# A change to a kernel

A Trainium2 kernel in Tile for eight cores. Each change is traced through the code before it is run; then its result is given, and at the end why.

## The inputs

From the reference program:

~~~python
D_MODEL = 1024
BATCH = 1
SEQ = 512
DEPTH = 2
N_A_LAYERS = DEPTH // 2
N_B_LAYERS = DEPTH - N_A_LAYERS
D_SSM = D_MODEL
SSM_GROUP = 16
N_GROUPS = D_SSM // SSM_GROUP
STATE = 64
N_HEADS = 16
HEAD_DIM = 64
D_ATT = N_HEADS * HEAD_DIM
D_FF = 2816
CONV_W = 3
Q_BLOCK = 128
EPS = 1e-6
DT_MIN = 1e-3
DT_MAX = 1e-1
kernel_name = "yoco_s5_stickbreaking_convffn"
_drawn_inputs = setup_float32
def setup_float32(seed: int = 0) -> dict:
    key = jax.random.key(0)
    ks = jax.random.split(key, 24)
    f32 = jnp.float32
    nrm = lambda k, shape, s: jax.random.normal(k, shape, f32) * s
    n_idx = jnp.arange(STATE, dtype=f32)
    return {
        "x": jax.random.normal(ks[0], (BATCH, SEQ, D_MODEL), f32),
        "norm_mix": 1.0 + nrm(ks[1], (DEPTH, D_MODEL), 0.02),
        "norm_ffn": 1.0 + nrm(ks[2], (DEPTH, D_MODEL), 0.02),
        "norm_kv": 1.0 + nrm(ks[3], (D_MODEL,), 0.02),
        "norm_final": 1.0 + nrm(ks[4], (D_MODEL,), 0.02),
        "ssm_w_in": nrm(ks[5], (N_A_LAYERS, D_MODEL, D_SSM), D_MODEL ** -0.5),
        "ssm_a_re": -0.5 * jnp.exp(nrm(ks[6], (N_A_LAYERS, N_GROUPS, STATE), 0.05)),
        "ssm_a_im": math.pi * n_idx + nrm(ks[7], (N_A_LAYERS, N_GROUPS, STATE), 0.01),
        "ssm_log_dt": jax.random.uniform(ks[8], (N_A_LAYERS, N_GROUPS), f32,
                                         minval=math.log(DT_MIN), maxval=math.log(DT_MAX)),
        "ssm_b_re": nrm(ks[9], (N_A_LAYERS, N_GROUPS, STATE, SSM_GROUP), (2 * SSM_GROUP) ** -0.5),
        "ssm_b_im": nrm(ks[10], (N_A_LAYERS, N_GROUPS, STATE, SSM_GROUP), (2 * SSM_GROUP) ** -0.5),
        "ssm_c_re": nrm(ks[11], (N_A_LAYERS, N_GROUPS, SSM_GROUP, STATE), (2 * STATE) ** -0.5),
        "ssm_c_im": nrm(ks[12], (N_A_LAYERS, N_GROUPS, SSM_GROUP, STATE), (2 * STATE) ** -0.5),
        "ssm_d": nrm(ks[13], (N_A_LAYERS, N_GROUPS, SSM_GROUP), 1.0),
        "ssm_w_glu": nrm(ks[14], (N_A_LAYERS, D_SSM, 2 * D_MODEL), D_SSM ** -0.5),
        "kv_w": nrm(ks[15], (D_MODEL, 2 * D_ATT), D_MODEL ** -0.5),
        "attn_w_q": nrm(ks[16], (N_B_LAYERS, D_MODEL, D_ATT), D_MODEL ** -0.5),
        "attn_w_o": nrm(ks[17], (N_B_LAYERS, D_ATT, D_MODEL), D_ATT ** -0.5),
        "ffn_w_up": nrm(ks[18], (DEPTH, D_MODEL, 2 * D_FF), D_MODEL ** -0.5),
        "ffn_conv_w": nrm(ks[19], (DEPTH, CONV_W, 1, D_FF), CONV_W ** -0.5),
        "ffn_conv_b": nrm(ks[20], (DEPTH, D_FF), 0.01),
        "ffn_w_down": nrm(ks[21], (DEPTH, D_FF, D_MODEL), D_FF ** -0.5),
    }
def setup_float32(seed=0):
    import zlib
    import numpy as np
    out = dict(_drawn_inputs(seed))
    spreads = {}
    factors = {'norm_mix': 5.397,
     'norm_ffn': 2.792,
     'norm_kv': 5.365,
     'norm_final': 2.871,
     'ssm_a_re': 8.0,
     'ssm_b_re': 3.203,
     'ssm_b_im': 3.168,
     'ssm_c_re': 3.215,
     'ssm_c_im': 3.161,
     'ffn_conv_b': 8.0}
    for name, (base, spread) in spreads.items():
        noise = np.random.default_rng([zlib.crc32(name.encode()), seed]).standard_normal(out[name].shape)
        drawn = base * np.exp(spread * noise) if base else spread * noise
        out[name] = __import__('jax').numpy.asarray(drawn.astype(out[name].dtype))
    for name, factor in factors.items():
        out[name] = (out[name] * factor).astype(out[name].dtype)
    return out
def setup_inputs():
    return {k: jnp.asarray(v).astype(jnp.bfloat16) for k, v in setup_float32(0).items()}
~~~

## The kernel

This version passes the check below. Parts that the changes do not touch are left out, as marked.

~~~python
import math
from contextlib import ExitStack
import numpy as np
import concourse.bass as bass
from concourse import mybir
G8 = [list(range(8))]
ACT = mybir.ActivationFunctionType
ALU = mybir.AluOpType
BF = mybir.dt.bfloat16
F32 = mybir.dt.float32
HF = mybir.dt.float16
AX8 = ("core_a", "core_b", "hbm")
TWO_PI = 6.2831845
MAGIC = 12582912.0
def input_shard_spec():
    return {
        "ssm_w_in": (None, None, AX8),
        "ssm_a_re": (None, AX8, None),
        "ssm_a_im": (None, AX8, None),
        "ssm_log_dt": (None, AX8),
        "ssm_b_re": (None, AX8, None, None),
        "ssm_b_im": (None, AX8, None, None),
        "ssm_c_re": (None, AX8, None, None),
        "ssm_c_im": (None, AX8, None, None),
        "ssm_d": (None, AX8, None),
        "attn_w_q": (None, None, AX8),
        "ffn_conv_w": (None, None, None, AX8),
        "ffn_conv_b": (None, AX8),
        "ffn_w_down": (None, AX8, None),
    }
def _consts():
    p = np.arange(128)
    ident = np.eye(128)
    bmask = (p[:, None] // 16 == p[None, :] // 16).astype(np.float32)
    tri = -(p[:, None] >= p[None, :]).astype(np.float32)
    ones = -np.ones((128, 128), np.float32)
    cm = (p[:, None] < p[None, :]).astype(np.float32)
    bm = np.where(cm > 0, 0.0, -60000.0)
    perm = np.zeros((128, 128))
    perm[p[:64] + 64, p[:64]] = 1
    perm[p[:64], p[:64] + 64] = -1
    tj = (p[:, None] == 32 * (p[None, :] % 4) + p[None, :] // 4).astype(np.float32)
    sel4 = (p[:, None] // 4 == p[None, :] // 4).astype(np.float32)
    b16 = np.concatenate([ident, bmask, perm, tri, ones, cm, bm, tj], 1)
    b16 = b16.astype(np.float16)
    sel32 = (p[:, None] % 32 == p[None, :] % 32).astype(np.float32)
    kv = np.tile(np.arange(9)[None, :], (128, 1))
    cv = np.tile((8 * np.arange(64))[None, :], (128, 1))
    sgn = np.where(p < 64, 1.0, -1.0)[:, None]
    even = ((p // 16) % 2 == 0).astype(np.float32)[:, None]
    hpi = np.full((128, 1), math.pi / 2)
    mhalf = np.full((128, 1), -0.5)
    f32 = np.concatenate([kv, cv, sgn, -sgn, even, 1 - even, hpi, mhalf, ident[:, 0:64], sel32, sel4], 1)
    return b16, f32.astype(np.float32)
def kernel(tc, ins, outs):
    nc = tc.nc
    out = outs[0]
    b16_np, f32_np = _consts()
    b16_d = nc.inline_tensor(b16_np, name="cst_b16")
    f32_d = nc.inline_tensor(f32_np, name="cst_f32")
    NF = f32_np.shape[1]
    pid = nc.sync.partition_id()
    with tc.sbuf_pool(name="sb", bufs=1) as sb:
        def T(shape, dt, name, tag=None, bufs=1):
            if tag is None:
                return sb.tile(shape, dt, name=name)
            return sb.tile(shape, dt, name=name, tag=tag, bufs=bufs)
        ET = mybir.EngineType
        cur = [None, None]
        stack = ExitStack()
        def scratch(name, engines=()):
            stack.close()
            if name:
                cur[0] = stack.enter_context(tc.sbuf_pool(name=name, bufs=1, reuse_waits="tile"))
                cur[1] = stack.enter_context(tc.psum_pool(name="p" + name, bufs=1, reuse_waits="tile"))
                stack.enter_context(tc.manual_schedule(engines=set(engines)))
        scratch("sc1", (ET.Pool, ET.SP, ET.PE, ET.DVE, ET.Activation))
        def S(shape, dt, name, tag=None, bufs=1):
            if tag is None:
                return cur[0].tile(shape, dt, name=name)
            return cur[0].tile(shape, dt, name=name, tag=tag, bufs=bufs)
        def PS(tag, shape=(128, 512), dt=F32, bufs=None):
            return cur[1].tile(list(shape), dt, name=tag, tag=tag, bufs=bufs or {"mm": 6, "acc": 2, "tr": 2, "b4": 1}[tag])
        V, A, P, TE, SY = nc.vector, nc.scalar, nc.gpsimd, nc.tensor, nc.sync
        cf = T([128, NF], F32, "cf")
        cb = T([128, 1024], HF, "cb")
        x0 = T([64, 1024], BF, "x0")
        ldt = T([128, 8], BF, "ldt")
        rowsA, rowsN, rowsB = T([16, 128], BF, "rowsA"), T([16, 128], BF, "rowsN"), T([8, 128], BF, "rowsB")
        bst = T([128, 2, 8, 16], BF, "bst")
        cnat = T([128, 192], BF, "cnat")
        win = T([128, 8, 128], BF, "win")
        dcol = T([128, 1], BF, "dcol")
        crow = T([8, 352], BF, "crow")
        wg = T([128, 8, 2, 128], BF, "wg")
        xtok, xT = T([128, 4, 128], BF, "xtok"), T([128, 512], BF, "xT")
        gcol, gcf = T([128, 1], BF, "gcol"), T([128, 1], F32, "gcf")
        wup = [T([128, 8, 2, 352], BF, f"wup{l}") for l in range(2)]
        wdn = [T([128, 3, 1024], BF, f"wdn{l}") for l in range(2)]
        wq = T([128, 8, 128], BF, "wq")
        wkv = T([128, 8, 2, 128], BF, "wkv")
        wo = T([128, 8, 1024], BF, "wo")
        gfin = T([128, 256], BF, "gfin")
        gnf = [T([128, 256], BF, f"gnf{l}") for l in range(2)]
        warm = T([128, 1], F32, "warm")
        V.memset(warm[:], 0.0)
        eps = T([128, 1], F32, "eps")
        V.memset(eps[:], 1e-6)
        onef = T([128, 1], F32, "onef")
        V.memset(onef[:], 1.0)
        CA = [S([128, 9, 4, 48], HF, f"CA{i}") for i in range(2)]
        mm_ = [S([128, 8, 64], HF, f"m{i}") for i in range(2)]
        rho = S([128, 8, 64], F32, "rho")
        V.memset(rho[:, :, 0:1], 0.0)
        for i in range(2):
            V.memset(CA[i][:, :, :, 16:32], 0.0)
            V.memset(mm_[i][:, :, 0:1], 0.0)
        A.dma_start(out=rowsA[0:8, :], in_=ins["ssm_a_re"][0].unsqueeze(1).to_broadcast([8, 2, 64]))
        A.dma_start(out=rowsA[8:16, :], in_=ins["ssm_a_im"][0].unsqueeze(1).to_broadcast([8, 2, 64]))
        A.dma_start(out=rowsN[:], in_=ins["norm_mix"].rearrange("l (k c) -> (l k) c", c=128))
        A.activation(warm[:], warm[:], ACT.Exp)
        P.dma_start(out=cb[:, 0:384], in_=b16_d[:, 0:384])
        P.dma_start(out=ldt[:], in_=ins["ssm_log_dt"][:, :].to_broadcast([128, 8]))
        for h in range(2):
            SY.dma_start(out=x0[32 * h:32 * h + 32, :], in_=ins["x"][0, bass.ds(pid * 32 + 256 * h, 32), :])
        P.dma_start(out=cf[:, 0:143], in_=f32_d[:, 0:143])
        bre = ins["ssm_b_re"][0].rearrange("g p h -> p g h")
        bim = ins["ssm_b_im"][0].rearrange("g p h -> p g h")
        P.dma_start(out=cnat[:, 0:64], in_=ins["ssm_c_re"][0].rearrange("g h p -> (g h) p"))
        P.dma_start(out=cnat[:, 64:128], in_=ins["ssm_c_im"][0].rearrange("g h p -> (g h) p"))
        bld = [(bst[0:64, 0], bre), (bst[64:128, 0], bim), (bst[0:64, 1], bim), (bst[64:128, 1], bre)]
        wsrc = ins["ssm_w_in"][0].rearrange("(k p) c -> p k c", p=128)
        for k in range(0, 8, 4):
            SY.dma_start(out=win[:, k:k + 4, :], in_=wsrc[:, k:k + 4, :])
            SY.dma_start(out=bld[k // 2][0], in_=bld[k // 2][1])
            SY.dma_start(out=bld[k // 2 + 1][0], in_=bld[k // 2 + 1][1])
        SY.dma_start(out=dcol[:], in_=ins["ssm_d"][0].rearrange("g h -> (g h)").unsqueeze(1))
        def after(d, gate):
            tc.add_manual_dep(d.ins, gate, mybir.DependencyInfo(mybir.DependencyClass.Sync, mybir.DependencyReason.DATA), reason="keeps the queue free for an exchange")
        def load_rest(gate):
            gsrc = ins["ssm_w_glu"][0].rearrange("(k p) c -> p k c", p=128)
            for v in (1, 0):
                for k in range(0, 8, 2):
                    d = SY.dma_start(out=wg[:, k:k + 2, v, :], in_=gsrc[:, k:k + 2, bass.ds(pid * 128 + 1024 * v, 128)])
                    if v and k == 0:
                        after(d, gate)
            SY.dma_start(out=xtok[:], in_=ins["x"][0].rearrange("(b p) c -> p b c", p=128)[:, :, bass.ds(pid * 128, 128)])
            def load_row(dst, src, eng=SY):
                for j in range(4):
                    eng.dma_start(out=dst[32 * j:32 * j + 32, :], in_=src[256 * j:256 * j + 256].unsqueeze(0).to_broadcast([32, 256]))
            def load_up(l, v, gate=None):
                src = ins["ffn_w_up"][l].rearrange("(k p) c -> p k c", p=128)
                for k, n in ((0, 2), (2, 1), (3, 2), (5, 1), (6, 2)):
                    d = SY.dma_start(out=wup[l][:, k:k + n, v, :], in_=src[:, k:k + n, bass.ds(pid * 352 + 2816 * v, 352)])
                    if gate is not None:
                        after(d, gate)
                        gate = None
            def load_down(l, gate=None):
                for i in range(3):
                    n = 128 if i < 2 else 96
                    for c in range(0, 1024, 512):
                        d = SY.dma_start(out=wdn[l][0:n, i, c:c + 512], in_=ins["ffn_w_down"][l, 128 * i:128 * i + n, c:c + 512])
                        if gate is not None:
                            after(d, gate)
                            gate = None
            load_up(0, 0)
            load_up(0, 1)
            SY.dma_start(out=gcol[:], in_=ins["norm_ffn"][0, bass.ds(pid * 128, 128)].unsqueeze(1))
            SY.dma_start(out=rowsB[0:8, :], in_=ins["norm_kv"].rearrange("(k c) -> k c", c=128))
            SY.dma_start(out=crow[0:6, :], in_=ins["ffn_conv_w"].rearrange("l t o c -> (l t o) c"))
            SY.dma_start(out=crow[6:8, :], in_=ins["ffn_conv_b"][:, :])
            def load_q(gate):
                kvs = ins["kv_w"].rearrange("(k p) c -> p k c", p=128)
                qsrc = ins["attn_w_q"][0].rearrange("(k p) c -> p k c", p=128)
                for k in range(0, 8, 2):
                    d = SY.dma_start(out=wq[:, k:k + 2, :], in_=qsrc[:, k:k + 2, :])
                    if k == 0:
                        after(d, gate)
                    SY.dma_start(out=wkv[:, k:k + 2, 0, :], in_=kvs[:, k:k + 2, bass.ds(pid * 128, 128)])
                    SY.dma_start(out=wkv[:, k:k + 2, 1, :], in_=kvs[:, k:k + 2, bass.ds(pid * 128 + 1024, 128)])
                SY.dma_start(out=cb[:, 384:1024], in_=b16_d[:, 384:1024])
                load_o(0, 5)
            def load_o(k0, k1, gate=None):
                for k in range(k0, k1):
                    for c in range(0, 1024, 512):
                        d = SY.dma_start(out=wo[:, k, c:c + 512], in_=ins["attn_w_o"][0, 128 * k:128 * k + 128, c:c + 512])
                        if gate is not None:
                            after(d, gate)
                            gate = None
            return load_row, load_up, load_down, load_q, load_o
        ident, bmask, perm, tri, mones, cmask, bneg, tjp = (cb[:, 128 * i:128 * i + 128] for i in range(8))
        kvec, cvec, sel32, sel4 = cf[:, 0:9], cf[:, 9:73], cf[:, 143:271], cf[:, 271:399]
        sgn, nsgn, mev, mod_, hpi, mhalf = (cf[:, 73 + i:74 + i] for i in range(6))
        def allgather(src, name, n, tag=None, dt=HF, stream=None):
            dst = S([128, 8, n], dt, name, tag, 3)
            with tc.collective(replica_groups=G8, shared_outs=[dst[:]], sems=1, stream=stream) as cc:
                inc = cc.remote_dma_broadcast_einops(dst[:], src, remote_sem=cc.sems[0], repeat="R p f -> S p R f")
                cc.wait_inc(cc.sems[0], inc, acquire=[dst[:]])
            return dst
        def alltoall(src, shape, pattern, name, sizes=None, tag=None, stream=None):
            dst = S(shape, HF, name, tag, 1)
            with tc.collective(replica_groups=G8, shared_outs=[dst[:]], sems=1, stream=stream) as cc:
                inc = cc.remote_dma_broadcast_einops(dst[:], src, remote_sem=cc.sems[0], rearrange=pattern, sizes=sizes)
                cc.wait_inc(cc.sems[0], inc, acquire=[dst[:]])
            return dst
        R, RN = T([128, 16], F32, "R"), T([128, 16], F32, "RN")
        pt = PS("tr")
        TE.matmul(pt[:, 0:16], rowsA[:, :], ident[0:16, 0:16], start=True, stop=True)
        V.tensor_copy(R[:], pt[:, 0:16])
        are, aim = R[:, 0:8], R[:, 8:16]
        g_nm0, g_nm1 = RN[:, 0:8], RN[:, 8:16]
        R2 = T([128, 8], F32, "R2")
        g_kv = R2[:, 0:8]
        cwt = T([128, 3, 8], F32, "cwt")
        def late_rows():
            pt = PS("tr")
            TE.matmul(pt[:, 0:8], rowsB[:, :], ident[0:8, 0:8], start=True, stop=True)
            V.tensor_copy(R2[:], pt[:, 0:8])
            pt = PS("tr")
            for i in range(3):
                n = 128 if i < 2 else 96
                TE.matmul(pt[0:n, 8 * i:8 * i + 8], crow[:, 128 * i:128 * i + n], ident[0:8, 0:8], start=True, stop=True, skip_group_check=True)
            V.tensor_copy(cwt[:, 0:2, :], pt[:, 0:16].rearrange("p (a b) -> p a b", a=2))
            V.tensor_copy(cwt[0:96, 2, :], pt[0:96, 16:24])
        def heat(n, tag="tr"):
            wt = PS(tag)
            for _ in range(n):
                TE.matmul(wt[:, 0:384], ident, cb[:, 0:384], start=True, stop=True)
# ... lines 229 to 251 left out
        def cos_sin(ang, shape, name, dt=F32):
            cs = S([shape[0], 2] + shape[1:], dt, "cs" + name)
            ab = S(shape, F32, "ab" + name)
            A.activation(cs[:, 1], ang[:], ACT.Sin, scale=TWO_PI)
            A.activation(ab[:], ang[:], ACT.Abs)
            A.activation(cs[:, 0], ab[:], ACT.Sin, scale=-TWO_PI, bias=hpi)
            return cs
        csk = cos_sin(angk, shk, "k")
        pt = PS("tr")
        for b in range(8):
            TE.matmul(pt[:, 64 * b:64 * b + 64], x0[:, 128 * b:128 * b + 128], ident[0:64, 0:64], start=True, stop=True, skip_group_check=True)
        heat(5, "acc")
        h0T = [T([128, 8, 32], HF, f"h0T{h}") for h in range(2)]
        h0g = [S([128, 8, 256], HF, f"h0g{h}") for h in range(2)]
        rb0, rc0 = S([128, 8, 64], HF, "rb0"), S([128, 64], HF, "rc0")
        for h in range(2):
            V.tensor_tensor(h0T[h][:], pt[:, 0:512].rearrange("p (b h t) -> p h b t", b=8, h=2)[:, h],
                            g_nm0.unsqueeze(2).to_broadcast([128, 8, 32]), ALU.mult)
        V.tensor_copy(cnat[:, 128:192], cnat[:, 0:64])
# ... lines 271 to 314 left out
        XY = S([128, 2, 8, 16], HF, "XY")
        V.tensor_tensor(XY[:, 0], m1[:, 0], m2[:, 1], ALU.add)
        V.tensor_tensor(XY[:, 1], m1[:, 1], m2[:, 0], ALU.subtract)
        def ks(a, k):
            return a.unsqueeze(1).to_broadcast([128, k, 8, 16])
        def kg(v, k):
            return ARh[:, v, 0:k, :].unsqueeze(3).to_broadcast([128, k, 8, 16])
# ... lines 322 to 330 left out
        def umm(h):
            upp[h] = PS("acc")
            h0v = h0g[h][:].rearrange("p r (k t) -> p k r t", k=8)
            for k in range(8):
                TE.matmul(upp[h][:, 0:256].rearrange("p (r t) -> p r t", r=8), win[:, k, :], h0v[:, k], start=(k == 0), stop=(k == 7), skip_group_check=True)
        def us_norm(h):
            V.tensor_tensor(us[:, :, 32 * h:32 * h + 32].rearrange("p r (R c) -> p r R c", R=8),
                            upp[h][:, 0:256].rearrange("p (R c r) -> p r R c", R=8, r=8),
                            rb0[:, :, 32 * h:32 * h + 32].rearrange("p R (c r) -> p r R c", r=8), ALU.mult)
# ... lines 340 to 345 left out
        def xtr():
            px = PS("tr")
            for b in range(4):
                TE.matmul(px[:, 128 * b:128 * b + 128], xtok[:, b, :], ident, start=True, stop=True, skip_group_check=True)
            A.copy(xT[:], px[:])
        W = S([128, 8, 192], HF, "W")
# ... lines 352 to 363 left out
        def heatb(n):
            for _ in range(n):
                TE.matmul(pB[:, 3, 256:512], ident, cb[:, 0:256], start=True, stop=True, skip_group_check=True)
# ... lines 367 to 377 left out
        Kd, Kj = S([128, 128], HF, "Kd"), S([128, 8, 2, 16], HF, "Kj")
        dcf = S([128, 1], F32, "dcf")
        P.tensor_copy(dcf[:], dcol[:])
        P.tensor_scalar(Kd[:], ident, dcf[:], None, op0=ALU.mult)
        yp = PS("acc")
        def heaty(n):
            for _ in range(n):
                TE.matmul(yp[:, 0:256], ident, cb[:, 0:256], start=True, stop=True, skip_group_check=True)
        heaty(4)
        pk = PS("tr")
        pkv = pk[:, 0:256].rearrange("p (j e h) -> p j e h", j=8, e=2)
        for gp in range(4):
            TE.matmul(pkv[32 * gp:32 * gp + 32], XY[:, 0, 2 * gp:2 * gp + 2, :].rearrange("p g h -> p (g h)"),
                      CA[0][:, 0:8, gp, :].rearrange("p k (e h) -> p k e h", e=3)[:, :, 0:3:2, :], start=True, stop=True, skip_group_check=True)
        for e, mk in enumerate((mev, mod_)):
            A.mul(Kj[:, :, e, :], pkv[:, :, e, :], mk)
        P.dma_start(out=cf[:, 143:399], in_=f32_d[:, 143:399])
        for kk in range(0, 9, 3):
            px = PS("tr", (128, 3, 4, 2, 16))
            for e in range(2):
                TE.matmul(px[:, :, :, e, :], perm, CA[0][:, kk:kk + 3, :, 32 * e:32 * e + 16], start=(e == 0), stop=True, skip_group_check=True)
            heaty(1)
            o = CA[1][:, kk:kk + 3, :, :]
            for e in range(2):
                A.copy(o[:, :, :, 32 * e:32 * e + 16], px[:, :, :, e, :])
        heaty(1)
        ypv = yp[:].rearrange("p (r c) -> p r c", r=8)
        TE.matmul(ypv[:], Kd[:], us[:], start=True, stop=False, skip_group_check=True)
        for j in range(8):
            for gp in range(4):
                g = slice(32 * gp, 32 * gp + 32)
                TE.matmul(ypv[g, j:8, :], Kj[g, j].rearrange("p e h -> p (e h)"), us[g, 0:8 - j, :], start=False, stop=False, skip_group_check=True)
        gl = T([128, 1], F32, "gl")
        A.activation(gl[:], warm[:], ACT.Gelu_apprx_tanh)
        Bt, Bu, St = (S([128, 8, 64], HF, n) for n in ("Bt", "Bu", "St"))
        pv = pB[:, :, 0:256].rearrange("p g (v e c) -> p v g e c", e=2, v=2)
        for t, v, tb in ((Bt, 0, cosT), (Bu, 1, sinT)):
            V.tensor_tensor(t[:].rearrange("p (g e) c -> p g e c", e=2), pv[:, v], tb.rearrange("p (g e) c -> p g e c", e=2), ALU.mult)
        V.tensor_tensor(Bt[:], Bt[:], Bu[:], ALU.add)
        V.tensor_tensor_scan(St[:].rearrange("p g c -> p (g c)"), rho[:].rearrange("p g c -> p (g c)"),
                             Bt[:].rearrange("p g c -> p (g c)"), 0.0, ALU.mult, ALU.add)
        for i, tb in enumerate((cosT, sinT)):
            V.tensor_tensor(mm_[i][:, :, 1:64], tb[:, :, 0:63], St[:, :, 0:63], ALU.mult)
        for i in range(2):
            for r in range(8):
                for e in range(2):
                    for gp in range(4):
                        TE.matmul(ypv[32 * gp:32 * gp + 32, r, :], CA[i][:, r + 1, gp, 16 * e:16 * e + 32],
                                  mm_[i][:, 2 * gp + e, :], start=False, stop=(i == 1 and e == 1), skip_group_check=True)
        ysb = [T([128, 256], HF, f"ysb{h}") for h in range(2)]
        yg = [T([128, 8, 256], HF, f"yg{h}") for h in range(2)]
        with tc.collective(replica_groups=G8, shared_outs=[y[:] for y in yg], sems=2, stream=1) as cc:
            incs = []
            for h in range(2):
                gate = A.activation(ysb[h][:].rearrange("p (c r) -> p c r", r=8), yp[:].rearrange("p (r h c) -> p h c r", r=8, h=2)[:, h], ACT.Gelu_apprx_tanh)
                incs.append(cc.remote_dma_broadcast_einops(yg[h][:], ysb[h][:], remote_sem=cc.sems[h], repeat="R p f -> S p R f"))
            for h in range(2):
                cc.wait_inc(cc.sems[h], incs[h], acquire=[yg[h][:]])
        xtr()
        scratch("sc2", (ET.Pool, ET.SP, ET.PE, ET.DVE, ET.Activation))
        xs, xps = [None, None], [None, None]
        wqs, wks, wvs = (T([128, 8, 128], HF, n) for n in ("wqs", "wks", "wvs"))
        def fold():
            P.tensor_scalar(g_nm1, g_nm1, 0.125, None, op0=ALU.mult)
            P.tensor_tensor(wqs[:], wq[:], g_nm1.unsqueeze(2).to_broadcast([128, 8, 128]), ALU.mult)
            P.tensor_tensor(wks[:], wkv[:, :, 0, :], g_kv.unsqueeze(2).to_broadcast([128, 8, 128]), ALU.mult)
        def foldv(k0, k1, eng=None):
            if eng is not None:
                eng.tensor_tensor(wvs[:, k0:k1], wkv[:, k0:k1, 1, :], g_kv[:, k0:k1].unsqueeze(2).to_broadcast([128, k1 - k0, 128]), ALU.mult)
                return
            for k in range(k0, k1):
                A.mul(wvs[:, k, :], wkv[:, k, 1, :], g_kv[:, k:k + 1])
        def rowpack(lhs, w, base, pz, c0):
            for k in range(8):
                for j in range(4):
                    TE.matmul(pz[32 * j:32 * j + 32, c0:c0 + 256], lhs(k), w[:, k, base + 256 * j:base + 256 * j + 256],
                              start=False, stop=(k == 7), skip_group_check=True)
        gz, sqs, hbs, hv, rss, nts, rbs, gates = {}, {}, {}, {}, {}, {}, {}, {}
        hkf, xas, sls, xgs = {}, {}, {}, {}
        def glu(h):
            for v in (1, 0):
                gz[h, v] = PS("mm")
                for k in range(8):
                    TE.matmul(gz[h, v][:, 0:256], wg[:, k, v, :], yg[h][:, k, :], start=(k == 0), stop=(k == 7), skip_group_check=True)
        def glu2(h):
            sg = T([128, 256], F32, f"sg{h}")
            A.activation(sg[:], gz[h, 1][:, 0:256], ACT.Tanh, scale=0.5)
            V.scalar_tensor_tensor(sg[:], sg[:], 1.0, gz[h, 0][:, 0:256], op0=ALU.add, op1=ALU.mult)
            xa = T([128, 256], HF, f"xa{h}")
            V.scalar_tensor_tensor(xa[:], sg[:], gcf[:], xTg[:, 256 * h:256 * h + 256], op0=ALU.mult, op1=ALU.add)
            x1 = T([128, 256], HF, f"x1{h}")
            V.scalar_tensor_tensor(x1[:], sg[:], 0.5, xT[:, 256 * h:256 * h + 256], op0=ALU.mult, op1=ALU.add)
            xas[h] = x1, xa
        def asend(h, mid=None):
            x1, xa = xas[h]
            ga, sl = S([128, 8, 256], HF, f"ga{h}", "gx", 3), S([128, 8, 2], F32, f"sl{h}")
            xgs[h] = xg = T([128, 8, 32], HF, f"xg{h}")
            ssl = S([128, 2], F32, f"ssl{h}")
            with tc.collective(replica_groups=G8, shared_outs=[ga[:], sl[:], xg[:]], sems=3, stream=h) as cc:
                i0 = cc.remote_dma_broadcast_einops(ga[:], xa[:], remote_sem=cc.sems[0], repeat="R p f -> S p R f")
                sqx = S([128, 256], F32, f"sqx{h}", "sqx", 1)
                A.activation(sqx[:], x1[:], ACT.Square)
                if mid is not None:
                    mid()
                pt = PS("tr")
                for b in range(2):
                    TE.matmul(pt[:, b:b + 1], sqx[:, 128 * b:128 * b + 128], onef[:], start=True, stop=True, skip_group_check=True)
                V.tensor_copy(ssl[:], pt[:, 0:2])
                i1 = cc.remote_dma_broadcast_einops(sl[:], ssl[:], remote_sem=cc.sems[1], repeat="R p f -> S p R f")
                i2 = cc.remote_dma_broadcast_einops(xg[:], x1[:].rearrange("p (s t) -> p s t", s=8), remote_sem=cc.sems[2], rearrange="R p S f -> S p R f")
                cc.wait_inc(cc.sems[0], i0, acquire=[ga[:]])
                cc.wait_inc(cc.sems[1], i1, acquire=[sl[:]])
                cc.wait_inc(cc.sems[2], i2, acquire=[xg[:]])
            sls[h] = sl
            hkf[h] = lambda k: ga[:, k, :].rearrange("p (r t) -> p r t", r=8)
        ars = {}
        def ars1(h):
            ar = S([128, 4], F32, f"ar{h}")
            rh = S([128, 2], HF, f"arh{h}")
            V.tensor_reduce(ar[:, 0:2], sls[h][:].rearrange("p r b -> p b r"), mybir.AxisListType.X, ALU.add)
            V.tensor_scalar(ar[:, 0:2], ar[:, 0:2], 1.0 / 1024, 1e-6, op0=ALU.mult, op1=ALU.add)
            P.tensor_tensor(rh[:], ar[:, 0:2], mhalf.to_broadcast([128, 2]), ALU.pow)
            ars[h] = rh
        def ars2(h):
            pr = PS("tr")
            for b in range(2):
                TE.matmul(pr[:, 128 * b:128 * b + 128], ars[h][:, b:b + 1].to_broadcast([128, 128]), ident, start=True, stop=True, skip_group_check=True)
            rb = S([128, 256], HF, f"rba{h}")
            gates["rb", h] = A.copy(rb[:], pr[:, 0:256])
            rbs[h] = rb[:]
        def res(h, sm, l, m):
            if l:
                TE.matmul(sm[:, 0:256], m, xs[h][:], start=True, stop=False, skip_group_check=True)
                return
            for r in range(8):
                TE.matmul(sm[32 * (r // 2):32 * (r // 2) + 32, 128 * (r % 2):128 * (r % 2) + 128], xgs[h][:, r, :], ident,
                          start=(r % 2 == 0), stop=False, skip_group_check=True)
        def nsq(h, name):
            junk = S([128, 256], HF, "junk" + name, "junk", 2)
            ss = T([128, 1], F32, "ss" + name)
            d = A.activation(junk[:], xps[h][:, 0:256], ACT.Square, accum_out=ss[:])
            if name[0] in "cd":
                after(d, gates["xh" + name].ins.name)
            sqs[h] = ss
        def nsqv(h, name):
            junk = S([128, 256], F32, "jv" + name, "jv", 1)
            sqs[h] = ss = T([128, 1], F32, "ss" + name)
            V.tensor_tensor_reduce(junk[:], hbs[h][:], hbs[h][:], 1.0, 0.0, ALU.mult, ALU.add, ss[:])
        xts = {}
        def ncast(h, name, gain=None):
            xh = T([128, 256], HF, "xh" + name)
            if gain is None:
                gates["xh" + name] = V.tensor_copy(xh[:], xps[h][:, 0:256])
                xs[h] = xh
            else:
                gates["xh" + name] = V.tensor_tensor(xh[:], xps[h][:, 0:256], gain[:], ALU.mult)
            hbs[h] = xh
        def ntr(h):
            pt = PS("tr", (128, 1024), HF)
            for b in range(2):
                TE.transpose(pt[:, 128 * b:128 * b + 128], hbs[h][:, 128 * b:128 * b + 128], ident)
            xts[h] = T([128, 256], HF, f"xt{h}", f"xt{h}", 2)
            A.copy(xts[h][:], pt[:, 0:256])
        def nsel(h, name, n=32):
            pt = PS("tr")
            TE.matmul(pt[:, 0:1], sel32, sqs[h][:], start=True, stop=True)
            nt = T([128, 2], F32, "nt" + name)
            V.tensor_scalar(nt[:, 0:1], pt[:, 0:1], 1.0 / 1024, 1e-6, op0=ALU.mult, op1=ALU.add)
            nts[h] = nt
        def npow(h):
            P.tensor_tensor(nts[h][:, 1:2], nts[h][:, 0:1], mhalf, ALU.pow)
            rss[h] = nts[h][:, 1:2]
        def nsend(h, name, mid=None):
            g, rb = S([128, 8, 256], HF, "g" + name, "gx", 3), S([128, 8, 32], HF, "rb" + name, "rb", 3)
            rc = S([128, 32], HF, "rc" + name, "rc", 2)
            with tc.collective(replica_groups=G8, shared_outs=[g[:], rb[:]], sems=2, stream=h) as cc:
                i0 = cc.remote_dma_broadcast_einops(g[:], xts[h][:], remote_sem=cc.sems[0], repeat="R p f -> S p R f")
                npow(h)
                gv = g[:].rearrange("p r (b j t) -> p r j b t", b=2, j=4)
                hkf[h] = lambda k: gv[:, :, k // 2, k % 2, :]
                rbs[h] = rb[:].rearrange("p r t -> p (r t)")
                if mid is not None:
                    mid()
                pr = PS("tr")
                TE.matmul(pr[:, 0:32], rss[h][0:32].to_broadcast([32, 128]), sel32[0:32, 0:32], start=True, stop=True)
                gates["rc" + name] = V.tensor_copy(rc[:], pr[:, 0:32])
                i1 = cc.remote_dma_broadcast_einops(rb[:], rc[:], remote_sem=cc.sems[1], repeat="R p f -> S p R f")
                cc.wait_inc(cc.sems[0], i0, acquire=[g[:]])
                cc.wait_inc(cc.sems[1], i1, acquire=[rb[:]])
        def hk(h, k):
            return hkf[h](k)
        gprev = [None] * 3
        acts, parts, rvs, sms = {}, {}, {}, {}
        gus, acs, gss = {}, {}, {}
        def table(func):
            return A.activation(gl[:], warm[:], func)
        def upmm(l, h, i, v):
            n = 128 if i < 2 else 96
            gus[l, h, i, v] = PS("mm")
            for k in range(8):
                TE.matmul(gus[l, h, i, v][0:n, 0:256].rearrange("p (r t) -> p r t", r=8),
                          wup[l][:, k, v, 128 * i:128 * i + n], hk(h, k),
                          start=(k == 0), stop=(k == 7), skip_group_check=True)
        def upe(l, h, i):
            n = 128 if i < 2 else 96
            gs = S([128, 258], F32, f"gs{l}{h}{i}", "gs", 6)
            if h == 0:
                V.memset(gs[0:n, 0:2], 0.0)
            else:
                V.tensor_copy(gs[0:n, 0:2], gss[l, 0, i][0:n, 256:258])
            V.tensor_tensor(gs[0:n, 2:258], gus[l, h, i, 0][0:n, 0:256], rbs[h][0:n], ALU.mult)
            gss[l, h, i] = gs
        def upg(l, h, i):
            upmm(l, h, i, 0)
            upe(l, h, i)
        def upc1(l, h, i):
            n = 128 if i < 2 else 96
            acs[l, h, i] = ac = S([128, 256], F32, f"ac{l}{h}{i}", "ac", 4)
            A.activation(ac[0:n], gss[l, h, i][0:n, 2:258], ACT.Identity, scale=cwt[0:n, i, 3 * l + 2:3 * l + 3], bias=cwt[0:n, i, 6 + l:7 + l])
        def upv2(l, h, i):
            n = 128 if i < 2 else 96
            gs, ac = gss[l, h, i], acs[l, h, i]
            for tap in (1, 0):
                V.scalar_tensor_tensor(ac[0:n], gs[0:n, tap:tap + 256], cwt[0:n, i, 3 * l + tap:3 * l + tap + 1], ac[0:n], op0=ALU.mult, op1=ALU.add)
        urs = {}
        def upu(l, h, i):
            if (l, h, i) in urs:
                return
            n = 128 if i < 2 else 96
            u = S([128, 256], F32, f"ur{l}{h}{i}", "ur", 3)[0:n, :]
            if l == 0 and (h == 0 or i == 0) or i == 2:
                V.tensor_tensor(u, gus[l, h, i, 1][0:n, 0:256], rbs[h][0:n], ALU.mult)
            else:
                A.copy(u, gus[l, h, i, 1][0:n, 0:256])
                P.tensor_tensor(u, u, rbs[h][0:n], ALU.mult)
            urs[l, h, i] = u
        def ups(l, h, i):
            n = 128 if i < 2 else 96
            if (l, h, i, 1) in gus and not (l == 0 and (h == 0 or i == 0) or i == 2):
                upu(l, h, i)
            A.activation(acs[l, h, i][0:n], acs[l, h, i][0:n], ACT.Silu)
        def upc2(l, h, i):
            upv2(l, h, i)
            ups(l, h, i)
        def upc(l, h, i):
            upc1(l, h, i)
            upc2(l, h, i)
        def upm(l, h, i):
            n = 128 if i < 2 else 96
            at = S([128, 256], HF, f"at{l}{h}{i}", "at", 6)
            upu(l, h, i)
            u = urs[l, h, i]
            gates[l, h, i] = V.tensor_tensor(at[0:n].rearrange("p (a s t) -> p s a t", a=2, s=8),
                            acs[l, h, i][0:n].rearrange("p (s a t) -> p s a t", s=8, a=2),
                            u.rearrange("p (s a t) -> p s a t", s=8, a=2), ALU.mult)
            acts[l, h, i] = at
        def up(l, h, i):
            upg(l, h, i)
            upmm(l, h, i, 1)
            upc(l, h, i)
            upm(l, h, i)
        pds = {}
        def dmm(l, h, c, a, i):
            n = 128 if i < 2 else 96
            TE.matmul(pds[l, h, c, a][:], acts[l, h, i][0:n, 128 * a:128 * a + 128],
                      wdn[l][0:n, i, 512 * c:512 * c + 512], start=(i == 0), stop=(i == 2), skip_group_check=True)
        def dms(l, h, c, a, i):
            n = 128 if i < 2 else 96
            TE.matmul(pds[l, h, c, a][:].rearrange("p (j c) -> p j c", j=4), acts[l, h, i][0:n, 128 * a:128 * a + 128],
                      wdn[l][0:n, i, :].rearrange("p (j s c) -> p s j c", j=4, s=2)[:, c], start=(i == 0), stop=(i == 2), skip_group_check=True)
        def down1(l, h, c0=None):
            for c in range(2) if c0 is None else (c0,):
                for a in range(2):
                    pds[l, h, c, a] = PS("mm")
                    for i in range(2):
                        dms(l, h, c, a, i)
        def downs(l, h, stream=1):
            dst = [S([128, 8, 128], HF, f"rv{l}{h}{c}", f"rvs{c}", 1) for c in range(2)]
            rvs[l, h] = dst
            own = [S([128, 4, 2, 128], HF, f"pt{l}{h}{c}", f"pt{c}", 1) for c in range(2)]
            with tc.collective(replica_groups=G8, shared_outs=[d[:] for d in dst], sems=2, stream=stream) as cc:
                incs = []
# ... lines 660 to 668 left out
        def summs(l, h, early=None):
            m = tjp if l else ident
            xps[h] = sm = PS("mm")
            res(h, sm, l, m)
            if early is not None:
                early()
            for c in range(2):
                for r in range(8):
                    TE.matmul(sm[:, 128 * c:128 * c + 128], m, rvs[l, h][c][:, r, :], start=False, stop=(r == 7), skip_group_check=True)
        def down2(l, h, c, own=None):
            if own is not None:
                part = own[:].rearrange("p (j a) c -> p j a c", a=2)
            else:
                if c == 0:
                    parts[l, h] = S([128, 4, 2, 256], HF, f"part{l}{h}", "part", 2)
                part = parts[l, h][:, 2 * c:2 * c + 2]
            for a in range(2):
                dmm(l, h, c, a, 2)
                eng = V.tensor_copy if a else A.copy
                eng(part[:, :, a, :], pds[l, h, c, a][:].rearrange("p (j c) -> p j c", j=2))
        def down(l, h, c):
            for a in range(2):
                pds[l, h, c, a] = PS("mm")
                for i in range(2):
                    dmm(l, h, c, a, i)
            down2(l, h, c)
        def send(l, h):
            rvs[l, h] = alltoall(parts[l, h][:].rearrange("p j a c -> p (j a c)"), [128, 8, 256], "R (S t) (q c) -> S (q t) R c",
                                 f"rv{l}{h}", sizes={"q": 8, "t": 16}, tag="rv", stream=h)
        def summ(l, h):
            xps[h] = sm = PS("mm")
            res(h, sm, l, ident)
            for r in range(8):
                TE.matmul(sm[:, 0:256], ident, rvs[l, h][:, r, :], start=False, stop=(r == 7), skip_group_check=True)
# ... lines 703 to 705 left out
        def proj(h, w, pz, c0):
            for k in range(8):
                TE.matmul(pz[:, c0:c0 + 256].rearrange("p (r t) -> p r t", r=8), w[:, k, :], hk(h, k),
                          start=(k == 0), stop=(k == 7), skip_group_check=True)
        def qproj(h):
            qp = PS("mm")
            proj(h, wqs, qp, 0)
            qTs[h] = T([128, 256], HF, f"qT{h}")
            V.tensor_tensor(qTs[h][:], qp[:, 0:256], rbs[h], ALU.mult)
        def kproj(h):
            kp = PS("mm")
            proj(h, wks, kp, 0)
            V.tensor_tensor(kT[:, 256 * h:256 * h + 256], kp[:, 0:256], rbs[h], ALU.mult)
        def vproj(h):
            vp = PS("mm")
            proj(h, wvs, vp, 0)
            vps[h] = vp
        vps = {}
        def vev(h):
            vTs[h] = T([128, 256], HF, f"vT{h}")
            V.tensor_tensor(vTs[h][:], vps[h][:, 0:256], rbs[h], ALU.mult)
        def vtr(h):
            if h == 0:
                vev(h)
            pt = PS("tr", (128, 1024), HF)
            for a in range(2):
                TE.transpose(pt[:, 128 * a:128 * a + 128], vTs[h][:, 128 * a:128 * a + 128], ident)
            V.tensor_copy(vv[:, 2 * h:2 * h + 2, :], pt[:, 0:256].rearrange("p (a c) -> p a c", a=2))
        def diag2(ap):
            return ap.rearrange("p (b c) -> p b c", c=128)[:, 0::2, :]
        def score(h, n, q):
# ... lines 737 to 743 left out
            TE.matmul(z[:, 0:256], kk[:, s0:s0 + 128], qq, start=True, stop=True, skip_group_check=True)
            TE.matmul(z[:, 256:wd], kk[:, s0 + 128:s0 + 256], qq[:, 128:256] if dg else qq, start=False, stop=True, skip_group_check=True)
            nm = f"{h}{n}{q}"
            L = S([128, 512], HF, "L" + nm, "L", 6)
            A.activation(L[:, 0:wd], z[:, 0:wd], ACT.Softplus)
            Ls[h, n, q] = L
        def maskL(h, n):
            L = Ls[h, n, h]
            if True:
                V.scalar_tensor_tensor(diag2(L[:, 0:384]), diag2(L[:, 0:384]), 60000.0, cmask.unsqueeze(1).to_broadcast([128, 2, 128]), op0=ALU.min, op1=ALU.mult)
        def weigh(h, n, q):
            z, L = zs[h, n, q], Ls[h, n, q]
            dg = q == h
            wd = 384 if dg else 512
            def acc(o, w, r):
                TE.matmul(o, w, r, start=False, stop=True, skip_group_check=True)
            if dg:
                acc(diag2(z[:, 0:384]), ident, bneg.unsqueeze(1).to_broadcast([128, 2, 128]))
            acc(z[:, 0:wd], tri, L[:, 0:wd])
            if dg:
                acc(z[:, 128:256], mones, L[:, 256:384])
            else:
                acc(z[:, 0:256], mones, L[:, 256:512])
                L1 = Ls[h, n, 1]
                acc(z[:].rearrange("p (e t) -> p e t", e=2), mones, L1[:, 0:256].unsqueeze(1).to_broadcast([128, 2, 256]))
                acc(z[:].rearrange("p (e t) -> p e t", e=2)[:, :, 128:256], mones, L1[:, 256:384].unsqueeze(1).to_broadcast([128, 2, 128]))
            w = S([128, 512], HF, f"w{h}{n}{q}", "w", 4)
            gates["w", h, n, q] = A.activation(w[:, 0:wd], z[:, 0:wd], ACT.Exp)
            return w
        def apply(h, n, q, w, first, last):
            if (h, 0) not in ops:
                ops[h, 0] = PS("tr")
            o = ops[h, 0][64 * n:64 * n + 64, :]
            vn = vv[:, :, 64 * n:64 * n + 64]
            TE.matmul(o[:, 0:256], vn[:, 2 * q, :], w[:, 0:256], start=first, stop=False, skip_group_check=True)
            if q == h:
                TE.matmul(o[:, 128:256], vn[:, 2 * q + 1, :], w[:, 256:384], start=False, stop=last, skip_group_check=True)
            else:
                TE.matmul(o[:, 0:256], vn[:, 2 * q + 1, :], w[:, 256:512], start=False, stop=last, skip_group_check=True)
        def osend(h):
            ob = T([128, 8, 32], HF, f"ob{h}")
            V.tensor_copy(ob[:], ops[h, 0][:, 0:256].rearrange("p (s t) -> p s t", s=8))
            obs[h] = alltoall(ob[:], [128, 8, 32], "R p S f -> S p R f", f"og{h}", stream=h)
        def oproj(h):
            xps[h] = wp = PS("mm")
            TE.matmul(wp[:, 0:256], ident, xs[h][:], start=True, stop=False, skip_group_check=True)
            rowpack(lambda k: obs[h][:, k, :], wo, 0, wp, 0)
        def x3(h):
            xs[h] = T([128, 256], HF, f"x3{h}")
            A.copy(xs[h][:], xps[h][:, 0:256])
        fin = {}
        def nfin(h):
            pt = PS("tr")
            TE.matmul(pt[:, 0:1], sel4, sqs[h][:], start=True, stop=True)
            nt = T([128, 2], F32, f"ntd{h}")
            if h:
                A.activation(nt[:, 0:1], pt[:, 0:1], ACT.Sqrt, scale=1.0 / 1024, bias=eps[:])
                V.reciprocal(nt[:, 1:2], nt[:, 0:1])
            else:
                V.tensor_scalar(nt[:, 0:1], pt[:, 0:1], 1.0 / 1024, 1e-6, op0=ALU.mult, op1=ALU.add)
                P.tensor_tensor(nt[:, 1:2], nt[:, 0:1], mhalf, ALU.pow)
            rss[h] = nt[:, 1:2]
        def fsend(h, mid=None):
            fy = S([128, 256], HF, f"fy{h}")
            gates["xhd%d" % h] = V.tensor_tensor(fy[:], xps[h][:, 0:256], gfin[:], ALU.mult)
            nsq(h, "d%d" % h)
            gy, gr = S([128, 8, 256], HF, f"fg{h}", "gx", 3), S([128, 8], F32, f"fr{h}")
            with tc.collective(replica_groups=G8, shared_outs=[gy[:], gr[:]], sems=2, stream=h) as cc:
                i0 = cc.remote_dma_broadcast_einops(gy[:], fy[:], remote_sem=cc.sems[0], repeat="R p f -> S p R f")
                if mid is not None:
                    mid()
                else:
                    nfin(h)
                i1 = cc.remote_dma_broadcast_einops(gr[:].unsqueeze(2), rss[h], remote_sem=cc.sems[1], repeat="R p f -> S p R f")
                cc.wait_inc(cc.sems[0], i0, acquire=[gy[:]])
                cc.wait_inc(cc.sems[1], i1, acquire=[gr[:]])
            fin[h] = gy, gr
        def finish(h):
            gy, gr = fin[h]
            fo = S([128, 8, 256], BF, f"fo{h}")
            dst = out[0, 256 * h:256 * h + 256, :].rearrange("(r t) (j c) -> (t j) r c", r=8, j=4)
            def mul(r):
                if r < 6:
                    V.tensor_scalar(fo[:, r], gy[:, r], gr[:, r:r + 1], None, op0=ALU.mult)
                else:
                    A.mul(fo[:, r], gy[:, r], gr[:, r:r + 1])
            for r in (0, 1, 6, 7, 2, 3, 4, 5):
                mul(r)
                if r % 2:
                    (A if r == 7 else SY).dma_start(out=dst[:, r - 1:r + 1], in_=fo[:, r - 1:r + 1])
        after(table(ACT.Silu), gate.ins.name)
        load_down(0, gate.ins.name)
        heat(9)
        glu(0)
        glu(1)
        xTg = T([128, 512], HF, "xTg")
        after(V.tensor_copy(gcf[:], gcol[:]), gate.ins.name)
        V.tensor_scalar(xTg[:], xT[:], gcf[:], None, op0=ALU.mult)
        V.tensor_scalar(gcf[:], gcf[:], 0.5, None, op0=ALU.mult)
        glu2(0)
        late_rows()
        def fa(l, h, i):
            upmm(l, h, i, 0)
            upe(l, h, i)
            upc1(l, h, i)
        def fb(l, h, i):
            upv2(l, h, i)
            ups(l, h, i)
        asend(0)
        glu2(1)
        upmm(0, 0, 0, 0)
        asend(1, lambda: ars1(0))
        ars2(0)
        load_q(gates["rb", 0].ins.name)
        upmm(0, 0, 0, 1)
        upe(0, 0, 0)
        upc1(0, 0, 0)
        ars1(1)
        fold()
        fb(0, 0, 0)
        fa(0, 0, 1)
        upm(0, 0, 0)
        upmm(0, 0, 1, 1)
        ars2(1)
        fb(0, 0, 1)
        fa(0, 0, 2)
        upm(0, 0, 1)
        upmm(0, 0, 2, 1)
        fb(0, 0, 2)
        fa(0, 1, 0)
        upm(0, 0, 2)
        upmm(0, 1, 0, 1)
        down(0, 0, 0)
        down(0, 0, 1)
        send(0, 0)
        foldv(0, 4)
        foldv(4, 8, P)
        fb(0, 1, 0)
        fa(0, 1, 1)
        upm(0, 1, 0)
        load_o(5, 8, gates[0, 1, 0].ins.name)
        upmm(0, 1, 1, 1)
        fb(0, 1, 1)
        fa(0, 1, 2)
        summ(0, 0)
        ncast(0, "b0", None)
        upm(0, 1, 1)
        nsq(0, "b0")
        upmm(0, 1, 2, 1)
        upv2(0, 1, 2)
        ntr(0)
        nsel(0, "b0")
        def mid():
            down1(0, 1)
            ups(0, 1, 2)
            table(ACT.Softplus)
            upm(0, 1, 2)
        nsend(0, "b0", mid)
        downs(0, 1)
        qproj(0)
        kproj(0)
        summs(0, 1)
        ncast(1, "b1", None)
        load_up(1, 0, gates["xhb1"].ins.name)
        load_row(gnf[1], ins["norm_ffn"][1])
        nsqv(1, "b1")
        score(0, 0, 0)
        score(0, 1, 0)
        ntr(1)
        table(ACT.Exp)
        vproj(0)
        maskL(0, 0)
        maskL(0, 1)
        nsel(1, "b1")
        w = {}
        def mid():
            w[0] = weigh(0, 0, 0)
            w[1] = weigh(0, 1, 0)
            table(ACT.Softplus)
            vtr(0)
        nsend(1, "b1", mid)
        w0, w1 = w[0], w[1]
        heat(3)
        apply(0, 0, 0, w0, True, True)
        apply(0, 1, 0, w1, True, True)
        osend(0)
        qproj(1)
        kproj(1)
        oproj(0)
        ncast(0, "c0", gnf[1])
        nsq(0, "c0")
        load_up(1, 1, gates["xhc0"].ins.name)
        vproj(1)
        ntr(0)
        nsel(0, "c0")
        vev(1)
        score(1, 0, 1)
        score(1, 1, 1)
        w = {}
        def mid():
            score(1, 0, 0)
            score(1, 1, 0)
            x3(0)
            table(ACT.Exp)
            maskL(1, 0)
            maskL(1, 1)
            vtr(1)
            w[0, 1] = weigh(1, 0, 1)
            w[1, 1] = weigh(1, 1, 1)
        nsend(0, "c0", mid)
        load_down(1, gates["w", 1, 0, 1].ins.name)
# ... lines 955 to 977 left out
        def mid():
            fb(1, 0, 1)
            fa(1, 0, 2)
            upmm(1, 0, 2, 1)
            upm(1, 0, 1)
# ... lines 983 to 998 left out
        def mid():
            down1(1, 1, 0)
            fb(1, 1, 2)
            nfin(0)
            down1(1, 1, 1)
            upm(1, 1, 2)
# ... lines 1005 to 1013 left out
~~~

## The check

Each version is built for the chip and then run in the instruction-level simulator with its race detector on. The run must end, and the outputs must be finite and agree with the reference within bounds. A version can fail by a data race, a semaphore race, a deadlock, NaN or inf, wrong values, a read of memory that it has not written, or a refusal by the build. The simulator fills memory that was never written with NaN and refuses most reads of bytes that still belong to an earlier tile. Tile gives a tile its slot at its first write; tiles of one tag take their slots in the order in which the code first writes them, while other ready work may be reordered; a deadlock over slots is found when the kernel is built. The race detector takes semaphore waits and drains, with what follows from them, as order. Queue order serves between TensorE's matmuls and transposes, except in the row-tile case below; on another engine it does not order a compute instruction's write after an earlier compute instruction's read, whatever the distance. It also counts as data races, when nothing orders them, two engines on one PSUM bank and 32-partition quadrant, reads included; two matmuls from different row tiles of one tiling mode into one bank and quadrant; and two Pool instructions in which different Q7 cores both read or both write the same 16 partitions, the cores being counted from each operand's start partition. A wait on an engine's compute instruction covers its earlier compute instructions. Most reads of SBUF or PSUM bytes last written under another tensor's name are refused, padding included.

## Change 1, to the kernel above

~~~diff
--- before.py
+++ after.py
@@ -475,13 +475,13 @@
             ssl = S([128, 2], F32, f"ssl{h}")
             with tc.collective(replica_groups=G8, shared_outs=[ga[:], sl[:], xg[:]], sems=3, stream=h) as cc:
                 i0 = cc.remote_dma_broadcast_einops(ga[:], xa[:], remote_sem=cc.sems[0], repeat="R p f -> S p R f")
-                sqx = S([128, 256], F32, f"sqx{h}", "sqx", 1)
+                sqx = S([128, 256], BF, f"sqx{h}", "sqx", 1)
                 A.activation(sqx[:], x1[:], ACT.Square)
                 if mid is not None:
                     mid()
                 pt = PS("tr")
                 for b in range(2):
-                    TE.matmul(pt[:, b:b + 1], sqx[:, 128 * b:128 * b + 128], onef[:], start=True, stop=True, skip_group_check=True)
+                    TE.matmul(pt[:, b:b + 1], sqx[:, 128 * b:128 * b + 128], mones[:, 0:1], start=True, stop=True, skip_group_check=True)
                 V.tensor_copy(ssl[:], pt[:, 0:2])
                 i1 = cc.remote_dma_broadcast_einops(sl[:], ssl[:], remote_sem=cc.sems[1], repeat="R p f -> S p R f")
                 i2 = cc.remote_dma_broadcast_einops(xg[:], x1[:].rearrange("p (s t) -> p s t", s=8), remote_sem=cc.sems[2], rearrange="R p S f -> S p R f")
@@ -841,7 +841,6 @@
         V.tensor_scalar(xTg[:], xT[:], gcf[:], None, op0=ALU.mult)
         V.tensor_scalar(gcf[:], gcf[:], 0.5, None, op0=ALU.mult)
         glu2(0)
-        late_rows()
         def fa(l, h, i):
             upmm(l, h, i, 0)
             upe(l, h, i)
@@ -851,6 +850,7 @@
             ups(l, h, i)
         asend(0)
         glu2(1)
+        late_rows()
         upmm(0, 0, 0, 0)
         asend(1, lambda: ars1(0))
         ars2(0)
~~~

### Trace

1. The hunks in order.
 - `asend`: `sqx` goes from F32 to BF, with tag "sqx", one buffer, shape [128, 256]. The slot falls from 1024 to 512 bytes per partition.
 - `asend`: the moving operand goes from `onef[:]` (F32 [128, 1]) to `mones[:, 0:1]` (fp16, a column of `cb`). The output stays `pt[:, b:b + 1]` in a "tr" bank.
 - `late_rows()` moves from before `asend(0)` to after `glu2(1)`. It touches `R2`, `cwt` and two "tr" tiles.

2. Is the BF `sqx` legal? `A.activation(sqx[:], x1[:], ACT.Square)` writes SBUF from an HF input, and the Trainium skill's ScalarE pages let an ACTIVATE handle bf16 or fp32 operands. There is no accumulator output. Rounding each square to 8 significant bits is small after 128 are summed in fp32 PSUM. The writer of `sqx` and its matmul reader keep their order, so nothing is found in the dtype of this tile.

3. Is a bf16 stationary operand beside an fp16 moving one new? Both are 16-bit. `umm` already pairs `win[:, k, :]` (BF) with `h0v[:, k]` (HF), and `onef`'s F32 partner leaves together with the F32 `sqx`. Shapes: stationary [128, 128], moving [128, 1], out [128, 1], for b = 0 and b = 1. The pairing holds.

4. Which columns are `mones`? The names unpack from `cb[:, 128 * i:128 * i + 128]`: ident 0, bmask 1, perm 2, tri 3, mones 4. So `mones[:, 0:1]` is `cb[:, 512:513]`, whose constant is `ones = -np.ones((128, 128), np.float32)`, that is -1.

5. Who writes `cb[:, 512]` before the first read? The early load is `P.dma_start(out=cb[:, 0:384], in_=b16_d[:, 0:384])`, columns 0 to 383 only. The other printed write is in `load_q`: `SY.dma_start(out=cb[:, 384:1024], in_=b16_d[:, 384:1024])`. The call order at the end is `asend(0)`, `glu2(1)`, `late_rows()`, `upmm(0, 0, 0, 0)`, `asend(1, ...)`, `ars2(0)`, then `load_q(gates["rb", 0].ins.name)`. The read in `asend(0)` is therefore traced before the write, and nothing makes the read wait for it.

6. Could the DMA nevertheless run early enough? Its queue predecessor, the first `wq` load, is tied by `after(d, gate)` to `gates["rb", 0]`, the `A.copy(rb[:], pr[:, 0:256])` of `ars2(0)`. That copy follows the matmul on `ars[0]`, which comes from `sls[0]`, filled by the broadcast of `ssl`, which is `V.tensor_copy(ssl[:], pt[:, 0:2])`, the result of the very matmul in question. Further, `cb[:, 384:1024]` is issued on SY after that gated load. So the bytes cannot land before `asend(0)`'s matmul has read them. On every schedule the read takes `cb[:, 512]` unwritten. In some left-out line `cb` might be written again, but the printed loads split it exactly at 384 and cover 1024, so another load would be redundant. `cb` has its slot already, from the early load, so this is not a missing slot: the bytes are in the tile but were never filled.

7. What follows, had the bytes been present? Each sum would be negative. `ars1` computes `ar * 1/1024 + 1e-6` and raises it to `mhalf` = -0.5 by `ALU.pow`; a negative base to a fractional power is not a real number. Nothing printed flips the sign back. With unwritten bytes, the NaN fill enters `pt` already, one stage earlier, and then travels through `ssl`, `sl` and `rbs`.

8. Is `late_rows` moved past a reader? It writes `cwt`, first used in `upc1(0, 0, 0)`, and `R2`, first used in `fold()`; both calls come after `asend(1)`. `rowsB` and `crow` come from `load_rest`, whose loads do not depend on `asend`. Nothing is read too early.

9. Do the "tr" slots still turn over? Two buffers: `asend(0)` takes one and is drained by `V.tensor_copy(ssl[:], ...)`; `late_rows` takes two, drained by the `R2` and `cwt` copies; `asend(1)` and `ars2(0)` follow. Each drain stands before the next first write that needs the slot, and the `late_rows` matmuls wait on loads only. No cycle appears.

10. Weighing: the moved call and the narrower tile hold. The certain fault is the matmul of `asend(0)` reading `cb[:, 512]` before its only printed load, which itself lies downstream of that matmul. The wrong sign is a second fault behind it, and would give NaN from the power. The forecast is a failure first at the read of never-written memory, with NaN as its visible consequence.

Verdict before the run: it reads memory that it has not written, or goes out of bounds (chance of passing: 2 in 100).

### Result

The version read memory that it had not written, or went out of bounds.

~~~text
concourse.bass_interp.WorkerFailure: Worker process crashed during simulation: 1 (exit code 1), 2 (exit code 1), 3 (exit code 1), 4 (exit code 1), 6 (exit code 1), 7 (exit code 1), 8 (exit code 1)
Worker 1 raised RuntimeError: Attempt to read data for sbuf tensor cb_108 (id: 7) accessed memory that's uninitialized
(The other workers' errors are in this exception's `raised`, and on stderr.)
~~~

## Trying a fix

Steps 5 and 6 found this fault: `cb_108` (id 7), named by worker 1, is the tile `cb`, whose column 512 `mones[:, 0:1]` reads before `load_q`. A separate BF column of +1 mends the read, and step 7's sign as well.

~~~diff
--- before.py
+++ after.py
@@ -109,4 +109,6 @@
         onef = T([128, 1], F32, "onef")
         V.memset(onef[:], 1.0)
+        onebf = T([128, 1], BF, "onebf")
+        V.memset(onebf[:], 1.0)
         CA = [S([128, 9, 4, 48], HF, f"CA{i}") for i in range(2)]
         mm_ = [S([128, 8, 64], HF, f"m{i}") for i in range(2)]
@@ -482,5 +484,5 @@
                 pt = PS("tr")
                 for b in range(2):
-                    TE.matmul(pt[:, b:b + 1], sqx[:, 128 * b:128 * b + 128], mones[:, 0:1], start=True, stop=True, skip_group_check=True)
+                    TE.matmul(pt[:, b:b + 1], sqx[:, 128 * b:128 * b + 128], onebf[:], start=True, stop=True, skip_group_check=True)
                 V.tensor_copy(ssl[:], pt[:, 0:2])
                 i1 = cc.remote_dma_broadcast_einops(sl[:], ssl[:], remote_sem=cc.sems[1], repeat="R p f -> S p R f")
~~~

The memset fills all 128 rows of `onebf` early, and both matmul operands are now BF, so the sums are defined and positive. The new column holds 2 bytes per partition before padding, a small addition. The moved `late_rows()` still precedes `upc1(0, 0, 0)` and `fold()`, and its two "tr" tiles are drained in order. The remaining risks are the rounding of the squares to bf16 and the left-out lines; both look slight. Chance of passing: 92 in 100.

The patched version passed the check.

The run confirms that the patched version finishes, finite and within bounds; it was not run on a chip. The patch cures the fault: `onebf` is written before its readers and holds +1. The BF `sqx`, the 16-bit moving operand and the moved `late_rows()` stay; only the reuse of a `cb` column is given up, for one small tile more. The run does not measure the rounding of the squares by itself.

## Why change 1 failed

The deciding rule is the check's: a plain matmul's read of memory that was never written is refused, and the message shows that refusal. A read traced before its write gets no wait on it. Before the change `onef[:]`, filled by `V.memset(onef[:], 1.0)` near the top of the kernel, protected these lines. The message prints no instruction, but the patched version replaces only this matmul's operand and adds the tile for it, so the refused read is this matmul's.

A chip would be harmed too (not run): by the code, the matmul would multiply by whatever the column held.

The trace in hindsight. The forecast was right. Steps 5 and 6 decided it, and step 4's index and value hold.

Steps 7 and 10 erred in a detail: they let the NaN fill enter `pt` and show as the consequence, whereas the run stopped at the read itself. Step 9 also said that the `late_rows` matmuls wait on loads only; they wait for their "tr" slots too, though no cycle follows from it, and the patched version, which keeps the moved call, passed. Step 8 placed the `rowsB` and `crow` loads in `load_rest` without seeing its call, which is not printed. Step 6 allowed for a left-out write of `cb`, and the result settles that none came in time. No run tests the negative sum of step 7: the first stopped at the read, and the patched version holds +1.

To carry over. When an operand is switched to a slice of a constant tile loaded in pieces, compute its columns and find which load fills them, and whether that load is traced before the read or gated on the read's own result.
